# A change to a kernel

A Trainium2 kernel in Tile for eight cores. Each change is traced through the code before it is run; then its result is given, and at the end why.

## The inputs

From the reference program:

~~~python
D_MODEL = 2048
BATCH = 1
SEQ = 256
DEPTH = 1
GLA_WIDTH = D_MODEL // 2
ATT_WIDTH = D_MODEL - GLA_WIDTH
MIX_WIDTH = GLA_WIDTH + ATT_WIDTH
GLA_HEADS = 4
GLA_DV = GLA_WIDTH // GLA_HEADS
GLA_DK = GLA_DV // 2
GLA_QK = GLA_HEADS * GLA_DK
GLA_GATE_RANK = 16
GLA_GATE_TAU = 16.0
GLA_CHUNK = 64
ATT_HD = 128
ATT_HEADS = ATT_WIDTH // ATT_HD
DIL_CONFIGS = ((128, 1), (512, 4), (2048, 16))
ATT_BLOCK = 128
ROPE_THETA = 10000.0
D_FF = 5632
FFN_RESIDUAL_WEIGHT = 0.5
EPS = 1e-6
IN_SIZES = (GLA_QK, GLA_QK, GLA_WIDTH, GLA_GATE_RANK, GLA_WIDTH, ATT_WIDTH, ATT_WIDTH, ATT_WIDTH)
D_IN = sum(IN_SIZES)
kernel_name = "hymba_gla_dilated_macaron_layer"
_drawn_inputs = setup_float32
def setup_float32(seed: int = 0) -> dict:
    key = jax.random.key(0)
    ks = jax.random.split(key, 20)
    f32 = jnp.float32
    def w(k_, shape, fan_in):
        return jax.random.normal(k_, shape, f32) * (fan_in ** -0.5)
    def gain(k_, n):
        return 1.0 + 0.02 * jax.random.normal(k_, (DEPTH, n), f32)
    return {
        "x": jax.random.normal(ks[0], (BATCH, SEQ, D_MODEL), f32),
        "ffn1_norm": gain(ks[1], D_MODEL),
        "ffn1_w_gate": w(ks[2], (DEPTH, D_MODEL, D_FF), D_MODEL),
        "ffn1_w_up": w(ks[3], (DEPTH, D_MODEL, D_FF), D_MODEL),
        "ffn1_w_down": w(ks[4], (DEPTH, D_FF, D_MODEL), D_FF),
        "mix_norm": gain(ks[5], D_MODEL),
        "w_in": w(ks[6], (DEPTH, D_MODEL, D_IN), D_MODEL),
        "gla_gate_up": w(ks[7], (DEPTH, GLA_GATE_RANK, GLA_QK), GLA_GATE_RANK),
        "gla_gate_bias": 0.1 * jax.random.normal(ks[8], (DEPTH, GLA_QK), f32),
        "gla_out_norm": gain(ks[9], GLA_DV),
        "att_q_norm": gain(ks[10], ATT_HD),
        "att_k_norm": gain(ks[11], ATT_HD),
        "w_out": w(ks[12], (DEPTH, MIX_WIDTH, D_MODEL), MIX_WIDTH),
        "ffn2_norm": gain(ks[13], D_MODEL),
        "ffn2_w_gate": w(ks[14], (DEPTH, D_MODEL, D_FF), D_MODEL),
        "ffn2_w_up": w(ks[15], (DEPTH, D_MODEL, D_FF), D_MODEL),
        "ffn2_w_down": w(ks[16], (DEPTH, D_FF, D_MODEL), D_FF),
    }
def setup_float32(seed=0):
    import zlib
    import numpy as np
    out = dict(_drawn_inputs(seed))
    spreads = {}
    factors = {'ffn1_norm': 5.268,
     'mix_norm': 3.346,
     'gla_gate_bias': 3.629,
     'gla_out_norm': 7.094,
     'att_q_norm': 8.0,
     'att_k_norm': 8.0,
     'ffn2_norm': 7.601}
    for name, (base, spread) in spreads.items():
        noise = np.random.default_rng([zlib.crc32(name.encode()), seed]).standard_normal(out[name].shape)
        drawn = base * np.exp(spread * noise) if base else spread * noise
        out[name] = __import__('jax').numpy.asarray(drawn.astype(out[name].dtype))
    for name, factor in factors.items():
        out[name] = (out[name] * factor).astype(out[name].dtype)
    return out
def setup_inputs():
    return {k: jnp.asarray(v).astype(jnp.bfloat16) for k, v in setup_float32(0).items()}
~~~

## The kernel

This version passes the check below. Parts that the changes do not touch are left out, as marked.

~~~python
import math
import numpy as np
import ml_dtypes
import concourse.bass as bass
from concourse import mybir
BF = mybir.dt.bfloat16
F32 = mybir.dt.float32
AF = mybir.ActivationFunctionType
ALU = mybir.AluOpType
AX = mybir.AxisListType
ET = mybir.EngineType
G = [list(range(8))]
C8 = ("core_a", "core_b", "hbm")
EPS = 1e-6
NEG = -1.0e30
T = 128
def input_shard_spec():
    return {
        "ffn1_w_gate": (None, None, C8),
        "ffn1_w_up": (None, None, C8),
        "ffn1_w_down": (None, C8, None),
        "ffn2_w_gate": (None, None, C8),
        "ffn2_w_up": (None, None, C8),
        "ffn2_w_down": (None, None, C8),
        "w_out": (None, None, C8),
        "mix_norm": (None, C8),
        "ffn2_norm": (None, C8),
    }
# ... lines 29 to 65 left out
def kernel(tc, ins, outs):
# ... lines 67 to 73 left out
    PE, V, A, P, S = nc.tensor, nc.vector, nc.scalar, nc.gpsimd, nc.sync
# ... lines 75 to 80 left out
    ):
        def bank(dt=F32):
            return pp.tile([128, 512 if dt == F32 else 1024], dt, tag="bank", name="bank")
        def psv(t, *shape):
            n = int(np.prod(shape))
            v = t[:, 0:n]
            if len(shape) == 2:
                v = v.rearrange("p (a b) -> p a b", a=shape[0])
            elif len(shape) == 3:
                v = v.rearrange("p (a b c) -> p a b c", a=shape[0], b=shape[1])
            return v
        b0 = [bp.tile([128, 2048], BF, name=f"b0_{h}") for h in range(2)]
        b1 = [bp.tile([128, 2048], BF, name=f"b1_{h}") for h in range(2)]
        ss2 = [bp.tile([128, T], F32, name=f"ss2_{h}") for h in range(2)]
        ss3 = [bp.tile([128, T], F32, name=f"ss3_{h}") for h in range(2)]
        wi = wp.tile([128, 16, 784], BF, name="wi")
# ... lines 97 to 105 left out
        fin = [t[:].rearrange("p (r j f) -> p r j f", j=2, r=8) for t in b1]
        xt = [tp.tile([128, 2048], BF, name=f"xt_{h}", tag="s4", bufs=6) for h in range(2)]
        ident = bp.tile([128, 128], BF, name="ident")
        vrow = bp.tile([128, 128], BF, name="vrow")
        vrow2 = bp.tile([128, 128], BF, name="vrow2")
        wgu = wp.tile([128, 16, 1472], BF, tag="wgu", name="wgu1")
        V.memset(ident[:], 1.0)
        V.memset(vrow[:], 0.0)
        P.affine_select(out=ident[:], in_=ident[:], pattern=[[-1, 128]], compare_op=ALU.is_equal, fill=0.0, base=0, channel_multiplier=1)
        A.dma_start(out=vrow[0:16, :], in_=ins["ffn1_norm"][0].rearrange("(k p) -> k p", p=128))
        wz = bp.tile([128, 512], BF, name="wz")
        V.memset(wz[:], 0.0)
        V.memset(vrow2[:], 0.0)
        def warm(n):
            b = bank()
            for i in range(n):
                PE.matmul(b[:], wz[:, 0:128], wz[:], start=i == 0, stop=i == n - 1)
        hist = []
        def after(ins_, dep):
            tc.add_manual_dep(ins_.ins, dep.ins.name, mybir.DependencyInfo(mybir.DependencyClass.Sync, mybir.DependencyReason.DATA), reason="behind a broadcast")
        hold = [None]
        def ld(o_, i_, pace=None):
            ins_ = S.dma_start(out=o_, in_=i_)
            if hold[0] is not None:
                after(ins_, hold[0])
                hold[0] = None
            if pace and len(hist) >= pace:
                tc.add_manual_dep(ins_.ins, hist[-pace].ins.name, mybir.DependencyInfo(mybir.DependencyClass.Sync, mybir.DependencyReason.DATA), reason="pace the queue")
            hist.append(ins_)
        def load_gu(w, gate, up, c, pace=None, n=2):
            gr, ur = (a[0].rearrange("(k p) n -> p k n", p=128) for a in (gate, up))
            ld(w[:, c : c + n, 0:704], gr[:, c : c + n, :], pace)
            ld(w[:, c : c + n, 768:1472], ur[:, c : c + n, :], pace)
        def gu_tails(w, c, n):
            P.tensor_copy(w[:, c : c + n, 704:768], w[:, c : c + n, 1408:1472])
        def load_x(c):
            for h in range(2):
                ld(xt[h][:, 512 * c : 512 * c + 512], x[0, h * T : (h + 1) * T, 512 * c : 512 * c + 512])
# ... lines 144 to 161 left out
        wd = wp.tile([128, 6, 2048], BF, tag="wd", name="wd1")
        P.memset(wd[64:128, 5, :], 0.0)
        xo = bp.tile([128, 2, 256], BF, name="xo")
        guw = bp.tile([128, 128], BF, name="guw")
# ... lines 166 to 183 left out
        bfc = bp.tile([128, 896], BF, name="bfc")
        ftc = bp.tile([128, 640], F32, name="ftc")
# ... lines 186 to 189 left out
        wo = wp.tile([128, 4, 2, 2, 256], BF, name="wo")
# ... lines 191 to 206 left out
        def load2(n):
            for _ in range(n):
                next(l2, None)
        epsc = bp.tile([128, 1], F32, name="epsc")
        P.memset(epsc[:], EPS)
        onec = bp.tile([128, 1], F32, name="onec")
        P.memset(onec[:], 1.0)
        ones_b = bp.tile([128, 128], BF, name="ones_b")
        P.memset(ones_b[:], 1.0)
        ones_hd = bp.tile([128, 128], BF, name="ones_hd")
        P.memset(ones_hd[:], 1.0 / 128)
        ones_dv = bp.tile([128, 128], BF, name="ones_dv")
        P.memset(ones_dv[:], 1.0 / 256)
        ones_f = bp.tile([128, 128], F32, name="ones_f")
        P.memset(ones_f[:], 1.0)
        inv_f = bp.tile([128, 128], F32, name="inv_f")
        P.memset(inv_f[:], 1.0 / (16 * 2048))
        hT = [bp.tile([128, 6, T], BF, name=f"hT_{h}") for h in range(2)]
        for h in range(2):
            P.memset(hT[h][64:128, 5, :], 0.0)
        epsm = bp.tile([128, 128], F32, name="epsm")
        P.memset(epsm[:], EPS / (16 * 2048))
        eps2 = bp.tile([128, 1], F32, name="eps2")
        P.memset(eps2[:], EPS * EPS)
        ropeC = bp.tile([128, 2, 256], F32, name="ropeC")
        ropeS = bp.tile([128, 2, 256], F32, name="ropeS")
        gf = bp.tile([128, 16], F32, name="gf")
        n2f, n3f = gf[:, 0:2], gf[:, 2:4]
        n1 = bp.tile([128, 16], F32, name="n1")
        kz = [bp.tile([128, 2, 128], BF, name=f"kz_{h}") for h in range(2)]
        for h in range(2):
            P.memset(kz[h][:], 0.0)
        def vec_cols(dst, rows):
            bt = bank(BF)
            PE.transpose(bt[:, 0:128], rows[:], ident[:])
            V.tensor_copy(dst[:], bt[:, 0:16])
        def rope_tables():
            V.tensor_scalar_mul(gf[:, 9:10], gf[:, 6:7], 128 ** -0.5)
            for i, c in ((0, 9), (1, 7)):
                V.tensor_scalar_mul(ropeC[:, i, :], cosT, gf[:, c : c + 1])
                V.tensor_scalar_mul(ropeS[:, i, :], sinT, gf[:, c : c + 1])
        cc_cm = tc.collective(replica_groups=G, shared_outs=shared, sems=28)
        with cc_cm as cc:
# ... lines 250 to 267 left out
            def send(dst, src, **kw):
                s = sems.pop()
                n = cc.remote_dma_broadcast_einops(dst, src, remote_sem=s, **kw)
                return lambda: cc.wait_inc(s, n, acquire=[dst])
            def a2a(dst, src):
                return send(dst, src, rearrange="R p S f -> S p R f")
            def ag(dst, src, pat="R p f -> S p R f"):
                return send(dst, src, repeat=pat)
            def rsqrt(dst, src, bias=None, scale=1.0):
                A.activation(dst, src, AF.Ln, bias=(epsc if bias is None else bias)[:, 0:1], scale=scale)
                A.activation(dst, dst, AF.Exp, scale=-0.5)
            xT = [tp.tile([128, 16, T], BF, name=f"xT_{h}", tag="s4", bufs=6) for h in range(2)]
            rb1 = [bp.tile([128, T], F32, name=f"rb1_{h}") for h in range(2)]
            rbh = [bp.tile([128, T], F32, name=f"rbh_{h}") for h in range(2)]
            def xpose(h, q):
                pt = bank(BF)
                pv = psv(pt, 4, T)
                for k in range(4):
                    kt = q * 4 + k
                    PE.transpose(pv[:, k, :], xt[h][:, kt * 128 : (kt + 1) * 128], ident[:])
                V.tensor_tensor(
                    out=xT[h][:, q * 4 : q * 4 + 4, :], in0=pv,
                    in1=n1[:, q * 4 : q * 4 + 4].unsqueeze(2).to_broadcast([128, 4, T]), op=ALU.mult,
                )
            ssx = bp.tile([128, 2], F32, name="ssx")
            def x_ss(h):
                junk = tp.tile([128, 2048], BF, name="junk", tag="s4", bufs=6)
                A.activation(junk[:], xt[h][:], AF.Square, accum_out=ssx[:, h : h + 1])
            dgs = [None, None]
            def x_rstd(h):
                rs = tp.tile([128, 1], F32, name="rs1", tag="c", bufs=8)
                rsqrt(rs[:], ssx[:, h : h + 1], scale=1.0 / 2048)
                dgs[h] = tp.tile([128, 128], F32, name="dg", tag="h", bufs=8)
                V.tensor_scalar_mul(dgs[h][:], ident[:], rs[:, 0:1])
            def x_rstd2():
                b = bank()
                for h in range(2):
                    PE.matmul(b[:, h * T : (h + 1) * T], ones_f[:], dgs[h][:], start=h == 0, stop=h == 1, skip_group_check=True)
                for h in range(2):
                    V.tensor_copy(rb1[h][:], b[:, h * T : (h + 1) * T])
                    V.tensor_scalar_mul(rbh[h][:], rb1[h][:], 0.5)
            def gu_banks():
                return [bank() for _ in range(3)]
            def gu_kt(w, xk, banks, kt):
                f, l = kt == 0, kt == 15
                b0, b1, b2 = banks
                for t in range(10):
                    if t < 4:
                        o_, c = b0[:, t * T : (t + 1) * T], t * 128
                    elif t < 8:
                        o_, c = b1[:, (t - 4) * T : (t - 3) * T], 768 + (t - 4) * 128
                    elif t == 8:
                        o_, c = b2[:, 0:T], 512
                    else:
                        o_, c = b2[:, 2 * T : 3 * T], 768 + 512
                    PE.matmul(o_, w[:, kt, c : c + 128], xk, start=f and t in (0, 4, 8), stop=l and t in (3, 7), skip_group_check=True)
            def gu_tail(w, xk, banks):
                for kt in range(16):
                    PE.matmul(banks[2][:, T : 2 * T], w[:, kt, 640:768], xk(kt), start=False, stop=kt == 15, skip_group_check=True)
            gsil = {}
            def gu_evac(banks, rb, h, part=(0, 1, 2), fin_=True):
                b0, b1, b2 = banks
                for i, (gsrc, usrc) in enumerate(
                    ((b0[:, 0 : 2 * T], b1[:, 0 : 2 * T]), (b0[:, 2 * T : 4 * T], b1[:, 2 * T : 4 * T]), (b2[:, 0 : 2 * T], None))
                ):
                    if i not in part:
                        continue
                    if (h, i) not in gsil:
                        g = tp.tile([128, 2, T], F32, name="gs", tag="f1", bufs=4)
                        V.tensor_tensor(out=g[:], in0=gsrc.rearrange("p (a t) -> p a t", a=2), in1=rb.unsqueeze(1).to_broadcast([128, 2, T]), op=ALU.mult)
                        s = gsil[h, i] = tp.tile([128, 2, T], F32, name="sg", tag="f1", bufs=4)
                        A.activation(s[:], g[:], AF.Silu)
                    if not fin_:
                        continue
                    s = gsil.pop((h, i))
                    if i < 2:
                        V.tensor_tensor(out=hT[h][:, 2 * i : 2 * i + 2, :], in0=s[:], in1=usrc.rearrange("p (a t) -> p a t", a=2), op=ALU.mult)
                    else:
                        V.tensor_tensor(out=hT[h][:, 4, :], in0=s[:, 0, :], in1=b2[:, 2 * T : 3 * T], op=ALU.mult)
                        V.tensor_tensor(out=hT[h][0:64, 5, :], in0=s[0:64, 1, :], in1=b2[64:128, T : 2 * T], op=ALU.mult)
# ... lines 348 to 377 left out
            xres = bp.tile([128, 2, 2, T], BF, name="xres")
            xrg = bp.tile([128, 2, 2, T], F32, name="xrg")
            x1 = [bp.tile([128, 2, T], F32, name=f"x1_{h}") for h in range(2)]
            def xres_t():
                pt = bank(BF)
                pv = psv(pt, 2, 2, T)
                for h in range(2):
                    for j in range(2):
                        PE.transpose(pv[:, h, j, :], xo[:, h, j * 128 : (j + 1) * 128], ident[:])
                V.tensor_copy(xres[:], pv)
            def xres_g():
                for j in range(2):
                    P.tensor_scalar_mul(xrg[:, :, j], xres[:, :, j], n2f[:, j : j + 1])
            def send_ss(sq, ssd):
                b = bank()
                for j in range(2):
                    PE.matmul(b[:, 0:T], ones_b[:], sq[:, j, :], start=j == 0, stop=j == 1)
                sr = tp.tile([16, T], F32, name="sr", tag="h", bufs=8)
                A.copy(sr[:], b[0:16, 0:T])
                return ag(ssd[:], sr[:], "R p f -> S (R p) f")
            def recv_norm(ssd, rn):
                b = bank()
                PE.matmul(b[:, 0:T], inv_f[:], ssd[:], start=True, stop=False, skip_group_check=True)
                PE.matmul(b[:, T : T + 1], ssd[:], inv_f[:, 0:1], start=False, stop=True, skip_group_check=True)
                rsqrt(rn[:], b[:, 0 : T + 1])
            s1b = [None, None]
            def sum1_pe(h):
                b = bank()
                bv = s1b[h] = psv(b, 2, T)
                for j in range(2):
                    for r in range(8):
                        PE.matmul(bv[:, j, :], ident[:], recv1[h][:, j, r, :], start=j == 0 and r == 0, stop=j == 1 and r == 7, skip_group_check=True)
            def sum1(h):
                t = tp.tile([128, 2, T], F32, name="t1", tag="f1", bufs=4)
                V.tensor_tensor(out=t[:], in0=s1b[h], in1=rbh[h][:].unsqueeze(1).to_broadcast([128, 2, T]), op=ALU.mult)
                pay = tp.tile([128, 2, T], BF, name="pay", tag="b5", bufs=6)
                for j in range(2):
                    V.scalar_tensor_tensor(out=pay[:, j], in0=t[:, j], scalar=n2f[:, j : j + 1], in1=xrg[:, h, j], op0=ALU.mult, op1=ALU.add)
                w = ag(xg2[h].rearrange("p r j t -> p r (j t)"), pay[:].rearrange("p j t -> p (j t)"))
                yield w
                V.tensor_tensor(out=x1[h][:], in0=t[:], in1=xres[:, h], op=ALU.add)
                sq = tp.tile([128, 2, T], BF, name="sq", tag="b5", bufs=6)
                A.activation(sq[:], x1[h][:], AF.Square)
                yield sq
            rn2 = [bp.tile([128, T + 1], F32, name=f"rn2_{h}") for h in range(2)]
            rn3 = [bp.tile([128, T + 1], F32, name=f"rn3_{h}") for h in range(2)]
            vt = [bp.tile([128, 256], BF, name=f"vt_{h}") for h in range(2)]
            glt = [bp.tile([128, 128], BF, name=f"glt_{h}") for h in range(2)]
            for h in range(2):
                P.memset(glt[h][:], 0.0)
            zb = [None, None]
            gates = [None, None]
            def win_d(h):
                b = db_[h] = bank()
                for kt in range(16):
                    xk = xg2[h][:, kt // 2, kt % 2, :]
                    PE.matmul(b[:, 0:272], xk, wi_d[:, kt, :], start=kt == 0, stop=kt == 15)
                    if kt % 4 == 3:
                        yield
            def win_d_evac(h):
                b = db_[h]
                A.activation(glt[h][:, 0:16], b[:, 256:272], AF.Copy, scale=rn2[h][:, T : T + 1])
                A.activation(vt[h][:], b[:, 0:256], AF.Copy, scale=rn2[h][:, T : T + 1])
            db_ = [None, None]
            eb = [None, None]
            def eps_mm(h):
                bq = eb[h] = bank()
                PE.matmul(psv(bq, 4, T), epsm[:], ss2[h][:].unsqueeze(1).to_broadcast([128, 4, T]), start=True, stop=False)
            def win_t(h):
                zb[h] = [bank(), bank()]
                for kt in range(16):
                    xk = xg2[h][:, kt // 2, kt % 2, :]
                    for t in range(4):
                        lw = wi_ab[:, kt, t, :] if t < 2 else wi_c[:, kt, (t - 2) * 128 : (t - 1) * 128]
                        PE.matmul(
                            zb[h][t // 2][:, (t % 2) * T : (t % 2 + 1) * T], lw, xk,
                            start=kt == 0 and t % 2 == 0, stop=kt == 15 and t % 2 == 1, skip_group_check=True,
                        )
                    if kt % 2 == 1:
                        yield
            def gate(h):
                bt = bank(BF)
                PE.transpose(bt[:, 0:T], glt[h][:], ident[:])
                glT = tp.tile([128, T], BF, name="glT", tag="q", bufs=10)
                V.tensor_copy(glT[:], bt[:, 0:T])
                yield
                bl = bank()
                PE.matmul(bl[:, 0:T], guw[:], glT[:], start=True, stop=True)
                a1 = tp.tile([128, T], F32, name="a1", tag="h", bufs=8)
                A.activation(a1[:], bl[:, 0:T], AF.Abs, bias=gf[:, 8:9])
                mn = tp.tile([128, T], F32, name="mn", tag="h", bufs=8)
                V.tensor_scalar(mn[:], bl[:, 0:T], gf[:, 8:9], 0.0, ALU.add, ALU.min)
                A.activation(a1[:], a1[:], AF.Exp, scale=-1.0)
                A.activation(a1[:], a1[:], AF.Ln, bias=onec[:, 0:1])
                yield
                V.tensor_tensor(out=mn[:], in0=mn[:], in1=a1[:], op=ALU.subtract)
                db = tp.tile([128, 3, 2, 64], F32, name="db", tag="f1", bufs=4)
                V.tensor_tensor_scan(out=db[:, 0].rearrange("p c t -> p (c t)"), data0=reset, data1=mn[:], initial=0.0, op0=ALU.mult, op1=ALU.add)
                V.tensor_tensor(out=db[:, 1], in0=db[:, 0], in1=db[:, 0, :, 31:32].to_broadcast([128, 2, 64]), op=ALU.subtract)
                V.tensor_tensor(out=db[:, 2], in0=db[:, 0, :, 63:64].to_broadcast([128, 2, 64]), in1=db[:, 0], op=ALU.subtract)
                yield
                EE = tp.tile([128, 2, 4, T], F32, name="EE", tag="s4", bufs=6)
                E, Er = EE[:, 0], EE[:, 1]
                A.activation(E[:, 0:3], db[:].rearrange("p a c t -> p a (c t)"), AF.Exp, scale=1.0 / 16)
                A.activation(E[:, 3], db[:, 1].rearrange("p c t -> p (c t)"), AF.Exp, scale=-1.0 / 16)
                dec = tp.tile([128, 2], F32, name="dec", tag="c", bufs=8)
                V.tensor_copy(dec[:], E[:, 0].rearrange("p (c t) -> p c t", c=2)[:, :, 63])
                rqs = rn2[h][:, 0:T]
                V.scalar_tensor_tensor(out=Er[:, 0:2], in0=E[:, 0:2], scalar=128 ** -0.5, in1=rqs.unsqueeze(1).to_broadcast([128, 2, T]), op0=ALU.mult, op1=ALU.mult)
                V.tensor_tensor(out=Er[:, 2:4], in0=E[:, 2:4], in1=rqs.unsqueeze(1).to_broadcast([128, 2, T]), op=ALU.mult)
                gates[h] = (Er, dec)
                yield
            qk = [bp.tile([128, 4, T], BF, name=f"qk_{h}") for h in range(2)]
            both = [bp.tile([128, 2, 2, T], BF, name=f"both_{h}") for h in range(2)]
            st_f = bp.tile([128, 256], F32, name="st_f")
            stb = [bp.tile([128, 256], BF, name=f"stb_{i}") for i in range(4)]
            mm = [{}, {}]
            def mix_a(h):
                d = mm[h]
                ts = slice(h * T, (h + 1) * T)
                Er, dec = gates[h]
                zt = tp.tile([128, 2, 4, T], F32, name="zt", tag="s4", bufs=6)
                zs = zt[:, 0]
                A.copy(zs[:, 0:2], psv(zb[h][0], 2, T))
                A.copy(zs[:, 2:4], psv(zb[h][1], 2, T))
                z4 = zs.rearrange("p (q n) t -> p q n t", q=2)
                sq = tp.tile([128, 4, T], BF, name="sqz", tag="b1", bufs=5)
                A.activation(sq[:], zs, AF.Square)
                t2 = zt[:, 1].rearrange("p (q n) t -> p q n t", q=2)
                for (o0, i0) in ((0, 64), (64, 0)):
                    V.tensor_tensor(
                        out=t2[o0 : o0 + 64], in0=z4[i0 : i0 + 64],
                        in1=ropeS[i0 : i0 + 64, :, ts].unsqueeze(2).to_broadcast([64, 2, 2, T]), op=ALU.mult,
                    )
                d["zt"], d["sq"], d["dec"] = zt, sq, dec
                P.tensor_tensor(out=kz[h][:, 0, 0:64], in0=zs[:, 1, 0:64], in1=Er[:, 2, 0:64], op=ALU.mult)
                if h == 0:
                    P.tensor_tensor(out=kz[h][:, 1, 64:128], in0=zs[:, 1, 64:128], in1=Er[:, 2, 64:128], op=ALU.mult)
                    P.tensor_scalar_mul(kz[h][:, 1, 0:64], kz[h][:, 0, 0:64], dec[:, 1:2])
                rz = d["rz"] = tp.tile([128, 2, T], F32, name="rz", tag="f1", bufs=4)
                P.tensor_tensor(out=rz[:], in0=zs[:, 2:4], in1=rn2[h][:, 0:T].unsqueeze(1).to_broadcast([128, 2, T]), op=ALU.mult)
                for nm, a, e in (("k2", 1, 3), ("q1", 0, 1), ("q3", 0, 0)):
                    d[nm] = tp.tile([128, T], BF, name=nm, tag="q", bufs=10)
                    P.tensor_tensor(out=d[nm][:], in0=zs[:, a], in1=Er[:, e], op=ALU.mult)
            def mix_a2(h):
                d = mm[h]
                ts = slice(h * T, (h + 1) * T)
                z4, t2 = (d["zt"][:, i].rearrange("p (q n) t -> p q n t", q=2) for i in range(2))
                tr = d["tr"] = tp.tile([128, 2, 4, T], F32, name="tr", tag="s4", bufs=6)
                t1 = tr[:, 0].rearrange("p (q n) t -> p q n t", q=2)
                V.tensor_tensor(out=t1, in0=z4, in1=ropeC[:, :, ts].unsqueeze(2).to_broadcast([128, 2, 2, T]), op=ALU.mult)
                V.tensor_tensor(out=t1, in0=t1, in1=t2, op=ALU.add)
            def mix_b(h):
                d = mm[h]
                bq = eb[h]
                PE.matmul(bq[:], ones_hd[:], d["sq"][:].rearrange("p a t -> p (a t)"), start=False, stop=True)
                tr = d["tr"]
                rsqrt(tr[:, 1], psv(bq, 4, T), bias=eps2)
                V.tensor_tensor(out=qk[h][:], in0=tr[:, 0], in1=tr[:, 1], op=ALU.mult)
            def mix_er(h):
                d = mm[h]
                er = d["er"] = tp.tile([128, 2, T], F32, name="er", tag="f1", bufs=4)
                A.activation(er[:], d["rz"][:], AF.Exp, scale=-1.0)
                yield
                A.activation(er[:], er[:], AF.Ln, bias=onec[:, 0:1])
                yield
                A.activation(er[:], er[:], AF.Exp, scale=-1.0)
                yield
                V.tensor_tensor(out=er[:], in0=er[:], in1=d["rz"][:], op=ALU.mult)
                yield
            def mix_c0(h):
                d = mm[h]
                nk = (h + 1) * T
                bs = bank()
                sv = psv(bs, 2, nk)
                for n in range(2):
                    PE.matmul(sv[:, n, :], ident[:], mhi[h], start=n == 0, stop=False, skip_group_check=True)
                    PE.matmul(sv[:, n, :], ident[:], mlo[h], start=False, stop=False, skip_group_check=True)
                d["sv"] = sv
            def mix_c(h):
                d = mm[h]
                sv = d["sv"]
                nk = (h + 1) * T
                for n in range(2):
                    for kb in range(h + 1):
                        PE.matmul(sv[:, n, kb * T : (kb + 1) * T], qk[h][:, n, :], qk[kb][:, 2 + n, :], start=False, stop=n == 1 and kb == h, skip_group_check=True)
                m = tp.tile([128, 2], F32, name="m", tag="c", bufs=8)
                V.tensor_reduce(out=m[:], in_=sv, axis=AX.X, op=ALU.max, negate=True)
                p = tp.tile([128, 2, nk], BF, name=f"p{h}", tag="b1", bufs=5)
                l = tp.tile([128, 2], F32, name="l", tag="c", bufs=8)
                for n in range(2):
                    A.activation(p[:, n, :], sv[:, n, :], AF.Exp, bias=m[:, n : n + 1], accum_out=l[:, n : n + 1])
                d["p"], d["l"] = p, l
            def mix_d(h):
                d = mm[h]
                bk = bank(BF)
                n = 2 - h
                for c in range(n):
                    PE.transpose(bk[:, c * T : (c + 1) * T], kz[h][:, c, :], ident[:])
                kk = d["kk"] = tp.tile([128, 2, T], BF, name="kk", tag="b1", bufs=5)
                A.copy(kk[:, 0:n], psv(bk, n, T))
            def mix_d2(h):
                d = mm[h]
                bg = bank()
                PE.matmul(bg[:, 0:T], d["k2"][:], d["q1"][:], start=True, stop=True)
                aT = d["aT"] = tp.tile([128, T], BF, name="aT", tag="q", bufs=10)
                V.tensor_tensor(out=aT[:], in0=bg[:, 0:T], in1=gmask, op=ALU.mult)
            def mix_u(h):
                d = mm[h]
                bu = bank()
                PE.matmul(bu[:, 0:256], d["kk"][:, 0, :], vt[h][:], start=True, stop=True)
                if h == 0:
                    bv = d["bv"] = bank()
                    PE.matmul(bv[:, 0:256], d["kk"][:, 1, :], vt[h][:], start=True, stop=True)
                    V.tensor_copy(stb[1][:], bu[:, 0:256])
                    V.tensor_copy(stb[2][:], bv[:, 0:256])
                else:
                    V.scalar_tensor_tensor(out=stb[3][:], in0=st_f[:], scalar=d["dec"][:, 0:1], in1=bu[:, 0:256], op0=ALU.mult, op1=ALU.add)
            def mix_e(h):
                d = mm[h]
                nk = (h + 1) * T
                V.reciprocal(d["l"][:], d["l"][:])
                pc = d["pc"] = tp.tile([128, 2, nk], BF, name=f"pc{h}", tag="b1", bufs=5)
                for n in range(2):
                    V.tensor_scalar_mul(pc[:, n, :], d["p"][:, n, :], d["l"][:, n : n + 1])
            def mix_f(h):
                d = mm[h]
                bp_ = bank(BF)
                ptv = psv(bp_, 2, h + 1, T)
                for n in range(2):
                    for kb in range(h + 1):
                        PE.transpose(ptv[:, n, kb, :], d["pc"][:, n, kb * T : (kb + 1) * T], ident[:])
                pT = d["pT"] = tp.tile([128, 2, h + 1, T], BF, name=f"pT{h}", tag="b1", bufs=5)
                V.tensor_copy(pT[:], ptv)
            def mix_g(h):
                d = mm[h]
                bo = bank()
                ov = d["ov"] = psv(bo, 2, T)
                for dv in range(2):
                    ds_ = slice(dv * 128, dv * 128 + 128)
                    PE.matmul(ov[:, dv, :], vt[h][:, ds_], d["aT"][:], start=dv == 0, stop=False, skip_group_check=True)
                    for c in range(2):
                        i = 2 * h + c
                        if i:
                            PE.matmul(ov[:, dv, c * 64 : c * 64 + 64], stb[i][:, ds_], d["q3"][:, c * 64 : c * 64 + 64], start=False, stop=dv == 1 and c == 1, skip_group_check=True)
                so = d["so"] = tp.tile([128, 2, T], BF, name="so", tag="b5", bufs=6)
                A.activation(so[:], ov, AF.Square)
            def mix_og(h):
                d = mm[h]
                og = d["og"] = tp.tile([128, 2, T], F32, name="og", tag="f1", bufs=4)
                for dv in range(2):
                    V.scalar_tensor_tensor(out=og[:, dv], in0=d["ov"][:, dv], scalar=gf[:, 4 + dv : 5 + dv], in1=d["er"][:, dv], op0=ALU.mult, op1=ALU.mult)
            def mix_ro(h):
                d = mm[h]
                br = bank()
                for dv in range(2):
                    PE.matmul(br[:, 0:T], ones_dv[:], d["so"][:, dv, :], start=dv == 0, stop=dv == 1)
                ro = d["ro"] = tp.tile([128, T], F32, name="ro", tag="h", bufs=8)
                rsqrt(ro[:], br[:, 0:T])
            def mix_h(h):
                d = mm[h]
                ba = bank()
                av = psv(ba, 2, T)
                for n in range(2):
                    for kb in range(h + 1):
                        PE.matmul(av[:, n, :], vt[kb][:, n * 128 : n * 128 + 128], d["pT"][:, n, kb, :], start=n == 0 and kb == 0, stop=n == 1 and kb == h, skip_group_check=True)
                V.tensor_tensor(out=both[h][:, 1], in0=d["og"][:], in1=d["ro"][:].unsqueeze(1).to_broadcast([128, 2, T]), op=ALU.mult)
                A.copy(both[h][:, 0], av)
                pay = tp.tile([128, 1, 2, T], BF, name="paym", tag="b5", bufs=6)
                hold[0] = V.tensor_copy(pay[:], both[h][:, bass.ds(vpar, 1)])
                load2((4, 15)[h])
                mixw[h] = ag(mixT[h].rearrange("p r j t -> p r (j t)"), pay[:].rearrange("p o j t -> p (o j t)"))
            mixw = [None, None]
            x2 = [bp.tile([128, 2, T], F32, name=f"x2_{h}") for h in range(2)]
            x2w = [None, None]
            x1g = [bp.tile([128, 2, T], F32, name=f"x1g_{h}") for h in range(2)]
            def pre_x2(h):
                V.tensor_tensor(out=x1g[h][:], in0=x1[h][:], in1=n3f.unsqueeze(2).to_broadcast([128, 2, T]), op=ALU.mult)
            def wout(h):
                b = bank()
                bv = psv(b, 2, T)
                for kt in range(16):
                    for j in range(2):
                        PE.matmul(bv[:, j, :], wo[:, kt // 4, (kt // 2) % 2, kt % 2, j * 128 : (j + 1) * 128], mixT[h][:, kt // 2, kt % 2, :], start=kt == 0 and j == 0, stop=kt == 15 and j == 1, skip_group_check=True)
                pay = tp.tile([128, 2, T], BF, name="pay", tag="b5", bufs=6)
                for j in range(2):
                    hold[0] = V.scalar_tensor_tensor(out=pay[:, j], in0=bv[:, j], scalar=n3f[:, j : j + 1], in1=x1g[h][:, j], op0=ALU.mult, op1=ALU.add)
                if h == 0:
                    load2(6)
                hold[0] = None
                w = ag(xg3[h].rearrange("p r j t -> p r (j t)"), pay[:].rearrange("p j t -> p (j t)"))
                V.tensor_tensor(out=x2[h][:], in0=x1[h][:], in1=bv, op=ALU.add)
                sq = tp.tile([128, 2, T], BF, name="sq", tag="b5", bufs=6)
                A.activation(sq[:], x2[h][:], AF.Square)
                return sq, w
            rh3 = [bp.tile([128, 1], F32, name=f"rh3_{h}") for h in range(2)]
            x2t = [bp.tile([128, 256], F32, name=f"x2t_{h}") for h in range(2)]
            def x2tok(h):
                xb = tp.tile([128, 2, T], BF, name="x2b", tag="b5", bufs=6)
                V.tensor_copy(xb[:], x2[h][:])
                bt = bank(BF)
                for j in range(2):
                    PE.transpose(bt[:, j * 128 : (j + 1) * 128], xb[:, j, :], ident[:])
                V.tensor_copy(x2t[h][:], bt[:, 0:256])
            def send_h(h):
                return [ag(hall[h][:, c].rearrange("p r t n -> p r (t n)"), hT[h][:, 2 * c : 2 * c + 2, :].rearrange("p t n -> p (t n)")) for c in range(3)]
            def down2(h, j):
                b = bank()
                for c in range(3):
                    for r in range(8):
                        for t in range(2):
                            PE.matmul(
                                b[:, 0:128], hall[h][:, c, r, t, :], wd2[:, r, 2 * c + t, j * 128 : (j + 1) * 128],
                                start=c == 0 and r == 0 and t == 0, stop=c == 2 and r == 7 and t == 1,
                            )
                y = tp.tile([128, 128], BF, name="y", tag="q", bufs=10)
                V.scalar_tensor_tensor(out=y[:], in0=b[:, 0:128], scalar=rh3[h][:, 0:1], in1=x2t[h][:, j * 128 : (j + 1) * 128], op0=ALU.mult, op1=ALU.add)
                return ag(fin[h][:, :, j, :], y[:])
            def store(h):
                S.dma_start(out=out[0, h * T : (h + 1) * T, :], in_=b1[h][:])
            def run(g):
                for _ in g:
                    pass
            def weave(main, side, n=1):
                i = 0
                for _ in main:
                    i += 1
                    if i % n == 0:
                        next(side, None)
            def waits(*ws):
                for w in ws:
                    w()
# ... lines 710 to 714 left out
            def xk1(h):
                return lambda kt: xT[h][:, kt, :]
            nb = [0]
            def bkt(n):
                for _ in range(n):
                    gu_kt(wgu, xT[1][:, nb[0], :], bk_b, nb[0])
                    nb[0] += 1
# ... lines 722 to 743 left out
            snd = [tp.tile([128, 2, 8, T], BF, name="snd", tag="s4", bufs=6) for _ in range(2)]
# ... lines 745 to 759 left out
            next(d)
            waits(*wa)
            sum1_pe(0)
            wx0, sq0 = sum1(0)
# ... lines 764 to 771 left out
            pre_x2(0)
            waits(wx0, ws0)
            recv_norm(ss2[0], rn2[0])
            run(win_d(0))
            win_d_evac(0)
            waits(*wb)
            sum1_pe(1)
            wt = win_t(0)
            g0 = gate(0)
            next(g0)
            s1 = sum1(1)
            wx1 = next(s1)
            next(wt)
            next(g0)
            sq1 = next(s1)
            next(wt)
            next(g0)
            next(wt)
            ws1 = send_ss(sq1, ss2[1])
            next(wt)
            next(wt)
            run(wt)
            load2(8)
            next(g0)
            mix_a(0)
            mix_a2(0)
            eps_mm(0)
            mix_c0(0)
            waits(wx1)
            wdd = win_d(1)
            next(wdd)
            mix_b(0)
            next(wdd)
            mix_d(0)
            mix_er0 = mix_er(0)
            next(mix_er0)
            next(mix_er0)
            next(mix_er0)
            next(wdd)
            mix_c(0)
            run(mix_er0)
            mix_u(0)
            mix_d2(0)
            run(wdd)
            waits(ws1)
            recv_norm(ss2[1], rn2[1])
            wt = win_t(1)
            mix_g(0)
            mix_e(0)
            next(wt)
            mix_f(0)
            mix_og(0)
            next(wt)
            mix_ro(0)
            mix_h(0)
            win_d_evac(1)
            g1 = gate(1)
            next(wt)
            next(g1)
            next(wt)
            next(g1)
            next(wt)
            next(g1)
            next(wt)
            next(g1)
            run(wt)
            waits(mixw[0])
            sqx0, wx0 = wout(0)
            mix_a(1)
            V.tensor_copy(st_f[:], mm[0]["bv"][:, 0:256])
            mix_a2(1)
            eps_mm(1)
            pre_x2(1)
            mix_c0(1)
            ws0 = send_ss(sqx0, ss3[0])
            mix_b(1)
            mix_er1 = mix_er(1)
            bk_a, bk_b = gu_banks(), gu_banks()
            def xk3(h):
                return lambda kt: xg3[h][:, kt // 2, kt % 2, :]
            waits(wx0, ws0)
            def side():
                mix_d(1)
                mix_u(1)
                next(mix_er1)
                yield
                mix_d2(1)
                next(mix_er1)
                mix_c(1)
                yield
                run(mix_er1)
                mix_g(1)
                yield
                recv_norm(ss3[0], rn3[0])
                mix_e(1)
                yield
                mix_f(1)
                mix_og(1)
                mix_ro(1)
                yield
                mix_h(1)
                waits(mixw[1])
                yield
                for c in range(0, 16, 4):
                    gu_tails(wgu2, c, 4)
                x2tok(0)
                yield
            sd = side()
            for kt in range(16):
                gu_kt(wgu2, xk3(0)(kt), bk_a, kt)
                if kt >= 1:
                    next(sd, None)
            run(sd)
            gu_tail(wgu2, xk3(0), bk_a)
            sqx1, wx1 = wout(1)
            waits(wx1)
            A.preload_act_table_set("silu_and_others")
            V.tensor_scalar_mul(rh3[0][:], rn3[0][:, T : T + 1], 0.5)
            gu_evac(bk_a, rn3[0][:, 0:T], 0)
            wh0 = send_h(0)
            ws1 = send_ss(sqx1, ss3[1])
            waits(*wh0)
            waits(ws1)
            f00 = down2(0, 0)
            for kt in range(16):
                gu_kt(wgu2, xk3(1)(kt), bk_b, kt)
                if kt == 4:
                    x2tok(1)
                    A.preload_act_table_set("natural_log_exp_and_others")
                    recv_norm(ss3[1], rn3[1])
                    A.preload_act_table_set("silu_and_others")
                    V.tensor_scalar_mul(rh3[1][:], rn3[1][:, T : T + 1], 0.5)
            gu_tail(wgu2, xk3(1), bk_b)
            gu_evac(bk_b, rn3[1][:, 0:T], 1)
            wh1 = send_h(1)
            f01 = down2(0, 1)
            waits(*wh1)
            waits(f00, f01)
            store(0)
            f10 = down2(1, 0)
            f11 = down2(1, 1)
            waits(f10, f11)
            store(1)
~~~

## The check

Each version is built for the chip and then run in the instruction-level simulator with its race detector on. The run must end, and the outputs must be finite and agree with the reference within bounds. A version can fail by a data race, a semaphore race, a deadlock, NaN or inf, wrong values, a read of memory that it has not written, or a refusal by the build. The simulator fills memory that was never written with NaN and refuses most reads of bytes that still belong to an earlier tile. Tile gives a tile its slot at its first write; tiles of one tag take their slots in the order in which the code first writes them, while other ready work may be reordered; a deadlock over slots is found when the kernel is built. The race detector takes semaphore waits and drains, with what follows from them, as order. Queue order serves between TensorE's matmuls and transposes, except in the row-tile case below; on another engine it does not order a compute instruction's write after an earlier compute instruction's read, whatever the distance. It also counts as data races, when nothing orders them, two engines on one PSUM bank and 32-partition quadrant, reads included; two matmuls from different row tiles of one tiling mode into one bank and quadrant; and two Pool instructions in which different Q7 cores both read or both write the same 16 partitions, the cores being counted from each operand's start partition. A wait on an engine's compute instruction covers its earlier compute instructions. Most reads of SBUF or PSUM bytes last written under another tensor's name are refused, padding included.

## Change 1, to the kernel above

~~~diff
--- before.py
+++ after.py
@@ -224,7 +224,7 @@
         hT = [bp.tile([128, 6, T], BF, name=f"hT_{h}") for h in range(2)]
         for h in range(2):
             P.memset(hT[h][64:128, 5, :], 0.0)
-        epsm = bp.tile([128, 128], F32, name="epsm")
+        epsm = bp.tile([128, 128], BF, name="epsm")
         P.memset(epsm[:], EPS / (16 * 2048))
         eps2 = bp.tile([128, 1], F32, name="eps2")
         P.memset(eps2[:], EPS * EPS)
@@ -432,17 +432,22 @@
                 for kt in range(16):
                     xk = xg2[h][:, kt // 2, kt % 2, :]
                     PE.matmul(b[:, 0:272], xk, wi_d[:, kt, :], start=kt == 0, stop=kt == 15)
-                    if kt % 4 == 3:
+                    if kt % 2 == 1:
                         yield
             def win_d_evac(h):
                 b = db_[h]
                 A.activation(glt[h][:, 0:16], b[:, 256:272], AF.Copy, scale=rn2[h][:, T : T + 1])
-                A.activation(vt[h][:], b[:, 0:256], AF.Copy, scale=rn2[h][:, T : T + 1])
+            def win_d_evac_v(h):
+                A.activation(vt[h][:], db_[h][:, 0:256], AF.Copy, scale=rn2[h][:, T : T + 1])
             db_ = [None, None]
             eb = [None, None]
+            ssb = [None, None]
+            def eps_cast(h):
+                ssb[h] = tp.tile([128, T], BF, name="ssb", tag="q", bufs=10)
+                P.tensor_copy(ssb[h][:], ss2[h][:])
             def eps_mm(h):
                 bq = eb[h] = bank()
-                PE.matmul(psv(bq, 4, T), epsm[:], ss2[h][:].unsqueeze(1).to_broadcast([128, 4, T]), start=True, stop=False)
+                PE.matmul(psv(bq, 4, T), epsm[:], ssb[h][:].unsqueeze(1).to_broadcast([128, 4, T]), start=True, stop=False)
             def win_t(h):
                 zb[h] = [bank(), bank()]
                 for kt in range(16):
@@ -453,8 +458,7 @@
                             zb[h][t // 2][:, (t % 2) * T : (t % 2 + 1) * T], lw, xk,
                             start=kt == 0 and t % 2 == 0, stop=kt == 15 and t % 2 == 1, skip_group_check=True,
                         )
-                    if kt % 2 == 1:
-                        yield
+                    yield
             def gate(h):
                 bt = bank(BF)
                 PE.transpose(bt[:, 0:T], glt[h][:], ident[:])
@@ -498,8 +502,11 @@
                 Er, dec = gates[h]
                 zt = tp.tile([128, 2, 4, T], F32, name="zt", tag="s4", bufs=6)
                 zs = zt[:, 0]
+                tr = d["tr"] = tp.tile([128, 2, 4, T], F32, name="tr", tag="s4", bufs=6)
+                A.copy(zs[:, 2:4], psv(zb[h][1], 2, T))
+                V.tensor_tensor(out=tr[:, 0, 0:2], in0=psv(zb[h][0], 2, T), in1=ropeC[:, 0, ts].unsqueeze(1).to_broadcast([128, 2, T]), op=ALU.mult)
                 A.copy(zs[:, 0:2], psv(zb[h][0], 2, T))
-                A.copy(zs[:, 2:4], psv(zb[h][1], 2, T))
+                V.tensor_tensor(out=tr[:, 0, 2:4], in0=psv(zb[h][1], 2, T), in1=ropeC[:, 1, ts].unsqueeze(1).to_broadcast([128, 2, T]), op=ALU.mult)
                 z4 = zs.rearrange("p (q n) t -> p q n t", q=2)
                 sq = tp.tile([128, 4, T], BF, name="sqz", tag="b1", bufs=5)
                 A.activation(sq[:], zs, AF.Square)
@@ -509,6 +516,7 @@
                         out=t2[o0 : o0 + 64], in0=z4[i0 : i0 + 64],
                         in1=ropeS[i0 : i0 + 64, :, ts].unsqueeze(2).to_broadcast([64, 2, 2, T]), op=ALU.mult,
                     )
+                V.tensor_tensor(out=tr[:, 0], in0=tr[:, 0], in1=zt[:, 1], op=ALU.add)
                 d["zt"], d["sq"], d["dec"] = zt, sq, dec
                 P.tensor_tensor(out=kz[h][:, 0, 0:64], in0=zs[:, 1, 0:64], in1=Er[:, 2, 0:64], op=ALU.mult)
                 if h == 0:
@@ -519,20 +527,13 @@
                 for nm, a, e in (("k2", 1, 3), ("q1", 0, 1), ("q3", 0, 0)):
                     d[nm] = tp.tile([128, T], BF, name=nm, tag="q", bufs=10)
                     P.tensor_tensor(out=d[nm][:], in0=zs[:, a], in1=Er[:, e], op=ALU.mult)
-            def mix_a2(h):
-                d = mm[h]
-                ts = slice(h * T, (h + 1) * T)
-                z4, t2 = (d["zt"][:, i].rearrange("p (q n) t -> p q n t", q=2) for i in range(2))
-                tr = d["tr"] = tp.tile([128, 2, 4, T], F32, name="tr", tag="s4", bufs=6)
-                t1 = tr[:, 0].rearrange("p (q n) t -> p q n t", q=2)
-                V.tensor_tensor(out=t1, in0=z4, in1=ropeC[:, :, ts].unsqueeze(2).to_broadcast([128, 2, 2, T]), op=ALU.mult)
-                V.tensor_tensor(out=t1, in0=t1, in1=t2, op=ALU.add)
             def mix_b(h):
                 d = mm[h]
                 bq = eb[h]
                 PE.matmul(bq[:], ones_hd[:], d["sq"][:].rearrange("p a t -> p (a t)"), start=False, stop=True)
-                tr = d["tr"]
-                rsqrt(tr[:, 1], psv(bq, 4, T), bias=eps2)
+                rsqrt(d["tr"][:, 1], psv(bq, 4, T), bias=eps2)
+            def mix_b2(h):
+                tr = mm[h]["tr"]
                 V.tensor_tensor(out=qk[h][:], in0=tr[:, 0], in1=tr[:, 1], op=ALU.mult)
             def mix_er(h):
                 d = mm[h]
@@ -561,6 +562,10 @@
                 for n in range(2):
                     for kb in range(h + 1):
                         PE.matmul(sv[:, n, kb * T : (kb + 1) * T], qk[h][:, n, :], qk[kb][:, 2 + n, :], start=False, stop=n == 1 and kb == h, skip_group_check=True)
+            def mix_c2(h):
+                d = mm[h]
+                sv = d["sv"]
+                nk = (h + 1) * T
                 m = tp.tile([128, 2], F32, name="m", tag="c", bufs=8)
                 V.tensor_reduce(out=m[:], in_=sv, axis=AX.X, op=ALU.max, negate=True)
                 p = tp.tile([128, 2, nk], BF, name=f"p{h}", tag="b1", bufs=5)
@@ -575,7 +580,7 @@
                 for c in range(n):
                     PE.transpose(bk[:, c * T : (c + 1) * T], kz[h][:, c, :], ident[:])
                 kk = d["kk"] = tp.tile([128, 2, T], BF, name="kk", tag="b1", bufs=5)
-                A.copy(kk[:, 0:n], psv(bk, n, T))
+                V.tensor_copy(kk[:, 0:n], psv(bk, n, T))
             def mix_d2(h):
                 d = mm[h]
                 bg = bank()
@@ -584,15 +589,21 @@
                 V.tensor_tensor(out=aT[:], in0=bg[:, 0:T], in1=gmask, op=ALU.mult)
             def mix_u(h):
                 d = mm[h]
-                bu = bank()
+                bu = d["bu"] = bank()
                 PE.matmul(bu[:, 0:256], d["kk"][:, 0, :], vt[h][:], start=True, stop=True)
                 if h == 0:
                     bv = d["bv"] = bank()
                     PE.matmul(bv[:, 0:256], d["kk"][:, 1, :], vt[h][:], start=True, stop=True)
-                    V.tensor_copy(stb[1][:], bu[:, 0:256])
-                    V.tensor_copy(stb[2][:], bv[:, 0:256])
+            def mix_s(h):
+                d = mm[h]
+                if h == 0:
+                    V.tensor_copy(stb[1][:], d["bu"][:, 0:256])
+                    yield
+                    V.tensor_copy(stb[2][:], d["bv"][:, 0:256])
+                    yield
                 else:
-                    V.scalar_tensor_tensor(out=stb[3][:], in0=st_f[:], scalar=d["dec"][:, 0:1], in1=bu[:, 0:256], op0=ALU.mult, op1=ALU.add)
+                    V.scalar_tensor_tensor(out=stb[3][:], in0=st_f[:], scalar=d["dec"][:, 0:1], in1=d["bu"][:, 0:256], op0=ALU.mult, op1=ALU.add)
+                    yield
             def mix_e(h):
                 d = mm[h]
                 nk = (h + 1) * T
@@ -777,134 +788,141 @@
             waits(*wb)
             sum1_pe(1)
             wt = win_t(0)
+            def nx(g, n=1):
+                for _ in range(n):
+                    next(g, None)
             g0 = gate(0)
             next(g0)
             s1 = sum1(1)
             wx1 = next(s1)
-            next(wt)
+            nx(wt, 2)
             next(g0)
+            win_d_evac_v(0)
+            eps_cast(0)
             sq1 = next(s1)
-            next(wt)
+            nx(wt, 2)
             next(g0)
-            next(wt)
+            nx(wt, 2)
             ws1 = send_ss(sq1, ss2[1])
-            next(wt)
-            next(wt)
+            next(g0)
             run(wt)
             load2(8)
-            next(g0)
+            eps_mm(0)
             mix_a(0)
-            mix_a2(0)
-            eps_mm(0)
             mix_c0(0)
             waits(wx1)
             wdd = win_d(1)
-            next(wdd)
+            nx(wdd, 3)
             mix_b(0)
-            next(wdd)
             mix_d(0)
-            mix_er0 = mix_er(0)
-            next(mix_er0)
-            next(mix_er0)
-            next(mix_er0)
-            next(wdd)
+            mix_b2(0)
+            nx(wdd, 3)
+            mix_u(0)
+            mix_s0 = mix_s(0)
+            next(mix_s0)
+            er0 = mix_er(0)
+            nx(er0, 3)
             mix_c(0)
-            run(mix_er0)
-            mix_u(0)
+            mix_c2(0)
             mix_d2(0)
             run(wdd)
             waits(ws1)
             recv_norm(ss2[1], rn2[1])
+            win_d_evac(1)
             wt = win_t(1)
+            next(mix_s0)
+            nx(er0)
+            nx(wt, 2)
             mix_g(0)
             mix_e(0)
-            next(wt)
+            nx(wt, 2)
+            mix_ro(0)
             mix_f(0)
+            nx(wt, 2)
             mix_og(0)
-            next(wt)
-            mix_ro(0)
             mix_h(0)
-            win_d_evac(1)
+            win_d_evac_v(1)
             g1 = gate(1)
-            next(wt)
             next(g1)
-            next(wt)
+            nx(wt, 2)
             next(g1)
-            next(wt)
+            eps_cast(1)
+            nx(wt, 2)
             next(g1)
-            next(wt)
+            nx(wt, 2)
             next(g1)
             run(wt)
+            V.tensor_copy(st_f[:], mm[0]["bv"][:, 0:256])
+            eps_mm(1)
+            mix_c0(1)
+            mix_a(1)
             waits(mixw[0])
             sqx0, wx0 = wout(0)
-            mix_a(1)
-            V.tensor_copy(st_f[:], mm[0]["bv"][:, 0:256])
-            mix_a2(1)
-            eps_mm(1)
+            mix_b(1)
+            mix_d(1)
+            ws0 = send_ss(sqx0, ss3[0])
+            mix_b2(1)
+            mix_u(1)
+            run(mix_s(1))
+            er1 = mix_er(1)
+            nx(er1, 3)
+            mix_c(1)
+            mix_c2(1)
+            mix_d2(1)
+            nx(er1)
+            mix_g(1)
             pre_x2(1)
-            mix_c0(1)
-            ws0 = send_ss(sqx0, ss3[0])
-            mix_b(1)
-            mix_er1 = mix_er(1)
-            bk_a, bk_b = gu_banks(), gu_banks()
+            warm(3)
+            bk_a = gu_banks()
             def xk3(h):
                 return lambda kt: xg3[h][:, kt // 2, kt % 2, :]
-            waits(wx0, ws0)
+            waits(wx0)
             def side():
-                mix_d(1)
-                mix_u(1)
-                next(mix_er1)
-                yield
-                mix_d2(1)
-                next(mix_er1)
-                mix_c(1)
-                yield
-                run(mix_er1)
-                mix_g(1)
-                yield
-                recv_norm(ss3[0], rn3[0])
                 mix_e(1)
+                mix_ro(1)
                 yield
                 mix_f(1)
                 mix_og(1)
-                mix_ro(1)
                 yield
                 mix_h(1)
-                waits(mixw[1])
-                yield
                 for c in range(0, 16, 4):
                     gu_tails(wgu2, c, 4)
-                x2tok(0)
+                yield
+                yield
+                waits(ws0)
+                recv_norm(ss3[0], rn3[0])
+                V.tensor_scalar_mul(rh3[0][:], rn3[0][:, T : T + 1], 0.5)
                 yield
             sd = side()
             for kt in range(16):
                 gu_kt(wgu2, xk3(0)(kt), bk_a, kt)
-                if kt >= 1:
-                    next(sd, None)
-            run(sd)
+                next(sd, None)
+                if kt == 8:
+                    waits(mixw[1])
+                    sqx1, wx1 = wout(1)
+                if kt == 10:
+                    ws1 = send_ss(sqx1, ss3[1])
             gu_tail(wgu2, xk3(0), bk_a)
-            sqx1, wx1 = wout(1)
-            waits(wx1)
+            waits(wx1, ws1)
+            recv_norm(ss3[1], rn3[1])
             A.preload_act_table_set("silu_and_others")
-            V.tensor_scalar_mul(rh3[0][:], rn3[0][:, T : T + 1], 0.5)
             gu_evac(bk_a, rn3[0][:, 0:T], 0)
             wh0 = send_h(0)
-            ws1 = send_ss(sqx1, ss3[1])
-            waits(*wh0)
-            waits(ws1)
-            f00 = down2(0, 0)
+            V.tensor_scalar_mul(rh3[1][:], rn3[1][:, T : T + 1], 0.5)
+            bk_b = gu_banks()
             for kt in range(16):
                 gu_kt(wgu2, xk3(1)(kt), bk_b, kt)
-                if kt == 4:
+                if kt == 6:
+                    x2tok(0)
+                if kt == 10:
                     x2tok(1)
-                    A.preload_act_table_set("natural_log_exp_and_others")
-                    recv_norm(ss3[1], rn3[1])
-                    A.preload_act_table_set("silu_and_others")
-                    V.tensor_scalar_mul(rh3[1][:], rn3[1][:, T : T + 1], 0.5)
             gu_tail(wgu2, xk3(1), bk_b)
             gu_evac(bk_b, rn3[1][:, 0:T], 1)
             wh1 = send_h(1)
+            waits(*wh0)
+            f00 = down2(0, 0)
             f01 = down2(0, 1)
+            f00 = down2(0, 0)
             waits(*wh1)
             waits(f00, f01)
             store(0)
~~~

### Trace

1. The diff, in order.
 - `epsm` becomes BF.
 - `win_d` yields every 2 trips (8 yields). `win_d_evac` is split, and `win_d_evac_v` writes `vt`.
 - `eps_cast` writes a new tile `ssb` (tag "q"), and `eps_mm` reads it.
 - `win_t` yields on each of 16 trips.
 - `mix_a` writes `tr` (tag "s4") from the `zb` banks; `mix_a2` is gone.
 - `mix_b`/`mix_b2`, `mix_c`/`mix_c2` and `mix_u`/`mix_s` are splits. The `kk` copy moves to Vector.
 - The main sequence is reordered: `warm(3)`, a later `bk_b`, `wout(1)` and the `ss3[1]` send inside the first gate/up loop, `recv_norm` moved, and the `down2(0, ...)` calls moved. `f00 = down2(0, 0)` now stands twice.

2. Does `eps_mm` read what was written? `P.tensor_copy(ssb[h][:], ss2[h][:])` has SBUF on both sides, which GpSimd may touch. `eps_cast(0)` follows the `ws0` wait ahead of `recv_norm(ss2[0], rn2[0])`; `eps_cast(1)` follows `waits(ws1)`. Each precedes its `eps_mm`. Both matmul operands are now bf16 with an fp32 bank. The constant 1e-6/32768 is about 3e-11, within bf16's range, and rounding shifts the epsilon term by under one percent. This holds.

3. Is `vt` written before its readers? `win_d_evac_v(0)` stands before `mix_u(0)`. `win_d_evac_v(1)` follows `mix_h(0)`, which reads only `vt[0]`, and precedes `mix_u(1)` and `mix_g(1)`. `glt[1]` is written by `win_d_evac(1)` before `gate(1)` reads it. These reads are covered.

4. Do the generators reach their ends? `gate` has four yields; `g0` gets four plain `next` calls and `g1` four, the last after `gates[h]` is set. `win_t` for h=0 runs 2+2+2 and then `run(wt)`: 16 trips. For h=1 it is seven pairs, then `run`. `win_d(1)` takes 3+3 and then `run`, covering 8. `mix_er` has 4 yields: `nx(er,3)` reaches the second Exp and `nx(er)` does the multiply, before `mix_og` reads it. `mix_s0` gets two, so `stb[1]` and `stb[2]` precede `mix_g(0)`; `run(mix_s(1))` writes `stb[3]` from `st_f`, copied just earlier. No trip is lost.

5. The rotary rewrite: `tr[:,0,0:2]` = z(q) times `ropeC[:,0]`, `tr[:,0,2:4]` = z(k) times `ropeC[:,1]`, then `zt[:,1]` (the sine half) is added. The old `z4` had q as the outer pair, so the product is the same. Each Vector instruction has one PSUM tensor input plus SBUF `ropeC`, legal by the Trainium skill's PSUM page, which allows at most one. ScalarE and Vector both read `zb` banks; Tile serialises two engines on one bank, so the interleaved copies are safe. `mix_b` fills `tr[:,1]` and `mix_b2` multiplies afterwards.

6. Slots. Tag "q" has 10: first writes go glT0, ssb0, k2, q1, q3, aT, glT1, ssb1, k2, q1, q3, aT. The eleventh needs glT0, read long before. Tag "s4" has 6: EE0, zt0, tr0, EE1, zt1, tr1 fit once `xT` and `snd` have been read. Tag "b1" has 5: sqz0, kk0, p0, pc0, pT0, then sqz1, kk1 over tiles already consumed. No cycle appears.

7. Banks: the pool's count is on a line left out; PSUM offers 8 per partition. In the second `win_t`, db1, bv0, zb1 twice, ov0, and short-lived br, bp and ba coexist; br is released by `rsqrt`, independent of later bank writes. Later `bk_a` takes three with ov1, one `wout` bank and short ones; `bk_b` begins after `bk_a`'s tail. No cycle appears here.

8. Reordered receives. `mix_h(1)` is traced at kt=2, `waits(mixw[1])` at kt=8, `ws1` is set at kt=10, and `waits(wx1, ws1)` follows the loop. `recv_norm(ss3[0])` runs in side's sixth piece, kt=5, after `waits(ws0)`, so `rn3[0]` precedes `gu_evac`. The `load2` counts stay 8, 4, 6, 15 in the same order, and `gu_tails` still follows the last. Which buffers `hall` and `xg3` share is left out; the waits before those sends are kept.

9. The end:
 `f00 = down2(0, 0)` / `f01 = down2(0, 1)` / `f00 = down2(0, 0)`.
 Is the first call harmless because it sends the same values? Each call ends in `ag(fin[h][:, :, j, :], y[:])`, and `send` does `s = sems.pop()` and starts a broadcast into that `dst`. So two broadcasts go from every core into each receiver's same bytes, `fin[0][:, r, 0, :]`. Their semaphores differ. The first call's lambda is overwritten by the second `f00`, so no `wait_inc` is ever placed for it.

10. Does anything else order those two writes? Between them stand only matmuls over `hall[0]` and Vector's `y`; the two `y` tiles sit in separate slots of tag "q", and no wait on the first transfer's arrival stands before the second send. The Trainium skill's DMA page says two DMAs through one queue are not ordered in their writes and that the completion semaphore is the ordering available. The wait on the second semaphore, or on `f01`'s, therefore does not establish that the first write has landed. The page's strongly ordered increment covers earlier writes of one engine only, and the detector credits semaphore waits and drains.

11. The reader: `waits(f00, f01)` and then `store(0)`, a DMA reading `b1[0]`, the memory under `fin[0]`. The first broadcast's write has no wait before this read, so it is an unordered write against a read as well as against the second write. `waits(*wh1)` belongs to sends issued before any of the three, so it covers none. Equal values do not create order.

12. Could the extra `sems.pop()` empty the pool? Printed sends, old version: 2 for `xg2`, 4 statistics, 2 `mixT`, 2 `xg3`, 6 `hall`, 4 `fin`, that is 20 of `sems=28`, now 21. The sends in `down1` and the filling of `sems` are left out, so exhaustion stays possible but unshown.

13. Weighing: the rotary, cast, generator and slot changes close. The duplicated `down2(0, 0)` leaves two broadcasts on the same `fin[0]` bytes with one wait dropped, which is present on every schedule. A refusal for lack of a semaphore is possible, but rests on unseen lines. The forecast is a data race on `b1[0]`.

Verdict before the run: it fails with a data race (chance of passing: 4 in 100).

### Result

The version failed with a data race.

~~~text
concourse.bass_interp.WorkerRaceCondition: Worker process crashed during simulation: 1 (exit code 1), 2 (exit code 1), 3 (exit code 1), 4 (exit code 1), 5 (exit code 1), 7 (exit code 1), 8 (exit code 1)
Worker 1 raised bass_rust.RaceCondition: Multi-core race on b1_0_110: prior op issued by core 0, current op issued by core 0 (detected on core 0)
WRITE(b1_0_110) without proper synchronization with prior op WRITE(b1_0_110) that updates collective_7_88 to 2, but this WRITE only waited on collective_7_88 >= 0.
Prior Instruction I-2128 :  PL RemoteDMABroadcastHostgenTriggerAnt wait:S[DVE_88]>=139 out=[dt.bfloat16@b1_0_110_set:[[2048, 128], [256, 8], [1, 128]]] in=[dt.bfloat16@y_2126_set:[[128, 128], [1, 128]]] contiguous_bytes=256 remote_sem=108 remote_sem_name=collective_7_88 local_sem_update=SyncUpdate(sync_type='semaphore', id=142, ant_name='DMAHOSTGEN1_88', update_mode='sem-add-imm', update_value=16, update_reg=None) src_stride_d=0 src_stride_i=262144 src_stride_j=0 dst_stride_s=512 dst_stride_i=262144 dst_stride_j=0 dim_i=128 dim_j=1 dst_shared=False cce=0 cce_dtype=0 replica_group_size=8 port_p [cut]
Current Instruction I-2232 :  PL RemoteDMABroadcastHostgenTriggerAnt wait:S[DVE_88]>=141 out=[dt.bfloat16@b1_0_110_set:[[2048, 128], [256, 8], [1, 128]]] in=[dt.bfloat16@y_2230_set:[[128, 128], [1, 128]]] contiguous_bytes=256 remote_sem=106 remote_sem_name=collective_5_88 local_sem_update=SyncUpdate(sync_type='semaphore', id=144, ant_name='DMAHOSTGEN3_88', update_mode='sem-add-imm', update_value=16, update_reg=None) src_stride_d=0 src_stride_i=262144 src_stride_j=0 dst_stride_s=512 dst_stride_i=262144 dst_stride_j=0 dim_i=128 dim_j=1 dst_shared=False cce=0 cce_dtype=0 replica_group_size=8 port [cut]
Prior Instruction Traceback:
File "kernel.py", line 923, in kernel
f00 = down2(0, 0)
File "kernel.py", line 706, in down2
return ag(fin[h][:, :, j, :], y[:])
File "kernel.py", line 275, in ag
return send(dst, src, r
~~~

## Trying a fix

Steps 9 and 10 found this. Prior I-2128 is the first `f00 = down2(0, 0)`, adding to `collective_7_88`; current I-2232, `remote_sem_name=collective_5_88`, is the repeated call writing `b1_0_110` having waited for `collective_7_88 >= 0`. Dropping the repeat suffices; `f01`, `f10` and `f11` are each sent once.

~~~diff
--- before.py
+++ after.py
@@ -923,5 +923,4 @@
             f00 = down2(0, 0)
             f01 = down2(0, 1)
-            f00 = down2(0, 0)
             waits(*wh1)
             waits(f00, f01)
~~~

Each part of `fin[0]` is then sent once, and `waits(f00, f01)` declares both counts before `store(0)` reads `b1[0]`. The printed sends fall from 21 back to 20 of 28, and one bank and one `y` fewer are needed. The remaining risk is a fault behind the first one, such as `send_h(1)` now standing before `waits(*wh0)` with `hall`'s memory left out, or wrong values. The earlier part ran as far as I-2232, which weighs for passing. Chance of passing: 88 in 100.

The patched version passed the check.

The run confirms the patch: with the repeat gone, no second fault showed, neither from `send_h(1)` standing before `waits(*wh0)` nor in the values. The patched version was not run on a chip. It cures the fault by removing the second push. It adds no wait and gives up no part of the change, since the repeat only sent the same bytes again. No other printed place needs mending. The counts of 21 and 20 printed sends include the one into `ss2[0]`, whose call is on a left-out line.

## Why change 1 failed

`cc.wait_inc` executes nothing by default: it declares that a semaphore will gain a count, and this core's later accesses of the `acquire` buffer wait for it. The first push's closure is never called, so the repeated push into the same bytes waits for none of its count. Before the change each `fin[h][:, :, j, :]` was pushed once, its closure called before `store(h)`.

On a chip only the checker objects, as far as the printed code shows: both calls use the same `hall[0]`, `wd2`, `rh3[0]` and `x2t[0]`, so the bytes are equal whichever lands last (not run).

The trace in hindsight. The forecast was right. Steps 9 and 10 decided it: the repeated call, the overwritten lambda and the unwaited first push.

False steps:
- Step 4, "For h=1 it is seven pairs": there are six `nx(wt, 2)`, 12 trips, and `run(wt)` does the last 4.
- Step 8, "side's sixth piece, kt=5": `recv_norm(ss3[0], rn3[0])` is in the fifth piece, reached at kt=4.
- Step 8, "the waits before those sends are kept": `waits(*wh0)` stood before `wh1 = send_h(1)` and now stands after it.
- Step 10, "stand only matmuls over `hall[0]` and Vector's `y`": the `down2(0, 1)` broadcast stands there too.
- Step 12, "4 statistics" among the printed sends: three such calls are printed, and the one for `ss2[0]` is left out.

The result settles step 12: the build got through, so the 21 sends that step 12 counts, with the left-out ones, did not empty the semaphores. The patched version has 20. Steps 7, 8 and 12 leaned on left-out lines; its pass shows that no fault of slots, banks or reordered receives was hidden there. Step 11's unordered `store(0)` read was not reached; the patch removes it.

To carry over. When a change repeats or moves a broadcast call, check that every returned wait closure is still called before the next push into, or read of, the same destination; rebinding its name before it is called drops this core's wait.
